# A change to a kernel

A Trainium2 kernel in Tile. Each change is traced through the code before it is run; then its result is given, and at the end why.

## The inputs

From the reference program:

~~~python
D_MODEL = 1024
BATCH = 1
SEQ = 512
DEPTH = 1
NSA_HEADS = 8
NSA_KV_HEADS = 2
NSA_HEAD_DIM = 64
NSA_GROUP = NSA_HEADS // NSA_KV_HEADS
NSA_WIDTH = NSA_HEADS * NSA_HEAD_DIM
CMP_BLOCK = 32
CMP_STRIDE = 16
SLC_BLOCK = 64
SLC_TOPK = 16
WINDOW = 512
Q_BLOCK = 128
FORCE_SCORE = 1e4
NEG_INF = -1e30
RWKV_HEADS = 8
RWKV_HEAD_DIM = 64
RWKV_WIDTH = RWKV_HEADS * RWKV_HEAD_DIM
DECAY_RANK = 64
ICLR_RANK = 64
VRES_RANK = 32
GATE_RANK = 128
LNX_EPS = 1e-5 * RWKV_HEAD_DIM
D_FF = 2816
CONV_WIDTH = 3
EPS = 1e-6
NSA_Q_COLS = NSA_WIDTH
NSA_KV_COLS = NSA_KV_HEADS * NSA_HEAD_DIM
NSA_GATE_COLS = NSA_HEADS * 3
RWKV_SPLITS = (RWKV_WIDTH, RWKV_WIDTH, RWKV_WIDTH, DECAY_RANK, ICLR_RANK, GATE_RANK)
RWKV_COLS = sum(RWKV_SPLITS)
MERGE_COLS = 2 * D_MODEL
IN_SPLITS = (NSA_Q_COLS, NSA_KV_COLS, NSA_KV_COLS, NSA_KV_COLS, NSA_KV_COLS, NSA_KV_COLS, NSA_KV_COLS, NSA_GATE_COLS, RWKV_COLS, MERGE_COLS)
IN_COLS = sum(IN_SPLITS)
N_ATT_GROUPS = 3
ATT_HEADS_PER_GROUP = 4
def setup_inputs(seed=0):
    out = dict(first_inputs(seed))
    for name, value in second_inputs(seed + 1).items():
        if name != "x":
            out[name + "_2"] = value
    return out
def setup_inputs(seed=0):
    import zlib
    import numpy as np
    out = dict(_drawn_inputs(seed))
    spreads = {}
    factors = {'qk_gain': 3.752,
     'rwkv_k_k': 14.975,
     'rwkv_ln_b': 3.709,
     'conv_b_2': 8.0,
     'mlstm_i_bias_2': 64.0,
     'ffn2_pre_g_2': 2.734,
     'ffn2_post_g_2': 3.935}
    for name, (base, spread) in spreads.items():
        noise = np.random.default_rng([zlib.crc32(name.encode()), seed]).standard_normal(out[name].shape)
        drawn = base * np.exp(spread * noise) if base else spread * noise
        out[name] = __import__('jax').numpy.asarray(drawn.astype(out[name].dtype))
    for name, factor in factors.items():
        out[name] = (out[name] * factor).astype(out[name].dtype)
    return out
~~~

## The kernel

This version passes the check below. Parts that the changes do not touch are left out, as marked.

~~~python
from contextlib import ExitStack
import numpy as np
import concourse.bass as bass
from concourse import mybir
F32 = mybir.dt.float32
F32R = mybir.dt.float32r
I32 = mybir.dt.int32
AF = mybir.ActivationFunctionType
ALU = mybir.AluOpType
AX = mybir.AxisListType
PSUM = bass.MemoryType.PSUM
DRAM = bass.MemoryType.DRAM
P = 128
T = 512
NT = 4
D = 1024
NK = 8
NEG = -1e30
NFF = 22
DECAY = float(np.float32(np.exp(np.float32(-0.5))))
W1_Q, W1_KC, W1_VC, W1_KS, W1_VS, W1_KW, W1_VW, W1_GL, W1_RW, W1_MG = (
    0, 512, 640, 768, 896, 1024, 1152, 1280, 1304, 3096)
W2_Q, W2_K, W2_V, W2_QK, W2_VM, W2_OM, W2_I, W2_F, W2_GA, W2_GM = (
    0, 1536, 3072, 4608, 6656, 7680, 8704, 8708, 8712, 9736)
def _rng(a, n=P):
    return np.arange(a, a + n)
def _weight_plan():
    plan = []
    def fm(name, cols, nk):
        for k in range(nk):
            plan.append((name, k, cols))
    def tm(name, c0, nk):
        for k in range(nk):
            plan.append((name, k, _rng(c0)))
            plan.append((name, k, _rng(c0 + P)))
# ... lines 36 to 38 left out
        for base in (4, 0, 8):
# ... lines 40 to 50 left out
    for m in range(NK):
        fm("w_out", _rng(m * P), NK)
    for m in range(NFF):
        fm("ffn_up", _rng(m * P), NK)
        fm("ffn_up", _rng(NFF * P + m * P), NK)
    for m in range(NK):
        fm("ffn_down", _rng(m * P), NFF)
    def swiglu(n):
        for m in range(NFF):
            fm(f"ffn{n}_w_gate_2", _rng(m * P), NK)
            fm(f"ffn{n}_w_up_2", _rng(m * P), NK)
        for m in range(NK):
            fm(f"ffn{n}_w_down_2", _rng(m * P), NFF)
    swiglu(1)
    for g in range(3):
        for base in (W2_Q, W2_K):
            for h in range(4):
                fm("w_in_2", _rng(base + (4 * g + h) * P), NK)
        for q in range(2):
            tm("w_in_2", W2_V + g * 512 + q * 256, NK)
    gates = -np.ones(P, int)
    gates[0:4] = _rng(W2_F, 4)
    gates[32:36] = _rng(W2_I, 4)
    fm("w_in_2", gates, NK)
# ... lines 75 to 78 left out
    for m in range(NK):
        fm("w_in_2", _rng(W2_OM + m * P), NK)
    for m in range(NK):
        fm("w_in_2", _rng(W2_GA + m * P), NK)
        fm("w_in_2", _rng(W2_GM + m * P), NK)
        fm("w_att_branch_2", _rng(m * P), 4)
        fm("w_mlstm_branch_2", _rng(m * P), NK)
    for m in range(NK):
        fm("w_out_2", _rng(m * P), NK)
    swiglu(2)
    return plan
_PLAN = _weight_plan()
NCH = (len(_PLAN) + 7) // 8
# ... lines 92 to 94 left out
    for s, (name, k, cols) in enumerate(_PLAN):
# ... lines 96 to 105 left out
def _vec_spec():
    names = [("norm_mix", 8), ("norm_ffn", 8), ("rwkv_mu", 14), ("rwkv_w0", 4), ("rwkv_a0", 4),
             ("rwkv_k_k", 4), ("rwkv_k_a", 4), ("rwkv_r_k", 4), ("qk_gain", 4), ("cmp_pe", 64),
             ("ffn_conv", 132), ("ffn1_pre_g_2", 8), ("ffn1_post_g_2", 8), ("mix_pre_g_2", 8),
             ("mix_post_g_2", 8), ("ffn2_pre_g_2", 8), ("ffn2_post_g_2", 8), ("conv_w_2", 64),
             ("conv_b_2", 16), ("mlstm_head_g_2", 8), ("if_bias", 1)]
    off, spec = 0, {}
    for n, c in names:
        spec[n] = (off, c)
        off += c
    return spec, off
_VEC, NVEC = _vec_spec()
def _pack_vecs(inp):
    out = np.zeros((P, NVEC), np.float32)
    def put(name, a):
        o, n = _VEC[name]
        out[:, o:o + n] = a.reshape(P, n)
    def col(a):
        return np.ascontiguousarray(a.reshape(-1, P).T)
# ... lines 125 to 141 left out
def _const_spec():
    names = [("ident", 128), ("pmask", 128), ("cmask", 128), ("g2mask", 128), ("rmask", 128),
             ("ones", 128), ("triu", 128), ("sel", 32), ("scan", 512), ("cadd", 128), ("cone", 128)]
    off, spec = 0, {}
    for n, c in names:
        spec[n] = (off, c)
        off += c
    return spec, off
_CST, NCST = _const_spec()
# ... lines 151 to 154 left out
    def put(name, a):
        o, n = _CST[name]
        out[:, o:o + n] = a
# ... lines 158 to 186 left out
    for g, dil in enumerate((1, 4, 16)):
# ... lines 188 to 215 left out
class Net:
    def __init__(self, tc, A, out, dbg=None, stop=None):
        self.tc, self.nc, self.A, self.out = tc, tc.nc, A, out
        self.dbg = dbg or {}
        self.stop = stop
        self.slot = 0
        self.cur = (-1, None, None)
        self.flip = 0
    def dump(self, name, ap):
        if name in self.dbg:
            d = self.dbg[name]
            if ap.dtype != F32:
                ap = ap.bitcast(F32)
            self.nc.sync.dma_start(d, ap)
    def vec(self, name, j=0, n=1):
        o, _ = _VEC[name]
        return self.vecs[:, o + j:o + j + n]
    def cst(self, name):
        o, n = _CST[name]
        return self.csts[:, o:o + n]
    def t(self, tag, bufs, shape=(P, T), dtype=F32):
        return self.ph.tile(list(shape), dtype, tag=tag, name=tag, bufs=bufs)
    def pool(self, name, space=None):
        kw = {} if space is None else {"space": space}
        return self.tc.tile_pool(name=name, bufs=1, reuse_waits="tile", **kw)
    def gx(self):
        return self.gp.tile([P, T], F32, tag="x", name="x", bufs=NK)
    def gsplit(self):
        return (self.gp.tile([P, T], F32R, tag="xh", name="xh", bufs=NK),
                self.gp.tile([P, T], F32R, tag="xl", name="xl", bufs=NK))
    def gt2(self, which, dtype=F32):
        return self.gp.tile([P, T], dtype, tag=which, name=which, bufs=NK)
    def tmp(self):
        return self.t(self.tmpt, self.ntmp)
    def stream(self, sm, tmp, ntmp):
        self.smt, self.tmpt, self.ntmp = sm, tmp, ntmp
    def small(self, n, tag, bufs=4):
        tag = f"{self.smt}_{tag}"
        return self.sp.tile([P, n], F32, tag=tag, name=tag, bufs=bufs)
    def ps(self, tag):
        tag = self.smt if tag == "sm" else tag
        return self.pp.tile([P, T], F32, tag=tag, name=tag, bufs=self.psb[tag])
    def next_slots(self, n=1):
        c, j = divmod(self.slot, 8)
        nc = self.nc
        if self.cur[0] != c:
            raw = self.wp.tile([P, 8 * P], F32, tag="wraw", name="wraw", bufs=2)
            nc.sync.dma_start(raw, self.A["wall"][c])
            hi = self.wp.tile([P, 8 * P], F32R, tag="whi", name="whi", bufs=2)
            lo = self.wp.tile([P, 8 * P], F32R, tag="wlo", name="wlo", bufs=2)
            nc.scalar.copy(hi, raw)
            nc.vector.tensor_tensor(lo, raw, hi.bitcast(F32), op=ALU.subtract)
            self.cur = (c, hi, lo)
        assert j + n <= 8
        self.slot += n
        _, hi, lo = self.cur
        return hi[:, j * P:(j + n) * P], lo[:, j * P:(j + n) * P]
    def linF(self, xs):
        nc = self.nc
        ps = self.ps("lin")
        n = len(xs)
        for k, (xh, xl) in enumerate(xs):
            wh, wl = self.next_slots()
            nc.tensor.matmul(ps, wh, xh, start=(k == 0), stop=False)
            nc.tensor.matmul(ps, wh, xl, start=False, stop=False)
            nc.tensor.matmul(ps, wl, xh, start=False, stop=(k == n - 1))
        return ps
    def linT(self, xs, sel, evac):
        nc = self.nc
        ws = [self.next_slots(2) for _ in xs]
        n = len(xs)
        for i in range(NT):
            ps = self.ps("lin")
            o = ps[:, 0:256]
            for k, (xh, xl) in enumerate(xs):
                wh, wl = ws[k]
                nc.tensor.matmul(o, sel(xh, i), wh, start=(k == 0), stop=False)
                nc.tensor.matmul(o, sel(xl, i), wh, start=False, stop=False)
                nc.tensor.matmul(o, sel(xh, i), wl, start=False, stop=(k == n - 1))
            evac(i, o)
    def evac(self, out, in_):
        self.flip ^= 1
        if self.flip:
            self.nc.scalar.copy(out, in_)
        else:
            self.nc.vector.tensor_copy(out, in_)
    def split(self, src, hi, lo):
        self.nc.scalar.copy(hi, src)
        self.nc.vector.tensor_tensor(lo, src, hi.bitcast(F32), op=ALU.subtract)
    def split_scaled(self, src, g, hi, lo):
        self.nc.scalar.activation(hi, src, AF.Copy, scale=g)
        self.nc.vector.scalar_tensor_tensor(lo, src, g, hi.bitcast(F32), op0=ALU.mult, op1=ALU.subtract)
    def rsqrt(self, a, tag="rsq"):
        nc = self.nc
        n = a.shape[-1]
        p = a.shape[0]
        y = self.small(n, tag + "y", 2)[:p]
        t = self.small(n, tag + "t", 2)[:p]
        nc.vector.tensor_scalar(y.bitcast(I32), a.bitcast(I32), -0.5, float(0x5F3759DF), op0=ALU.mult, op1=ALU.add)
        for k in range(3):
            nc.vector.tensor_tensor(t, y, y, op=ALU.mult)
            nc.vector.scalar_tensor_tensor(t, t, -0.5, a, op0=ALU.mult, op1=ALU.mult)
            nc.vector.scalar_tensor_tensor(a if k == 2 else y, t, 1.5, y, op0=ALU.add, op1=ALU.mult)
    def stat_add(self, acc, src, scale=1.0):
        nc = self.nc
        sq = self.tmp()
        nc.scalar.activation(sq, src, AF.Square, scale=scale)
        if acc is None:
            return sq
        nc.vector.tensor_tensor(sq, sq, acc, op=ALU.add)
        return sq
    def stat_cols(self, acc, mul, add, orders=(1,)):
        nc = self.nc
        no = len(orders)
        ps = self.ps("sm")
        pv = ps[:, 0:NT * 32].rearrange("p (i e) -> p i e", i=NT)
        cols = self.small(4 * no, "statc", 2)
        for oi, dil in enumerate(orders):
            for i in range(NT):
                a = acc[:, i * P:(i + 1) * P] if dil == 1 else acc[:, i::dil]
                nc.tensor.matmul(pv[:, i, :], a, self.cst("ones")[:, 0:32], start=True, stop=True)
            nc.vector.tensor_scalar(cols[:, 4 * oi:4 * oi + 4], pv[:, :, 0], mul, add, op0=ALU.mult, op1=ALU.add)
        self.rsqrt(cols)
        return cols
    def bcast_rows(self, cols, out):
        nc = self.nc
        ps = self.ps("sm")
        for i in range(NT):
            nc.tensor.transpose(ps[:, i * P:(i + 1) * P], cols[:, i:i + 1].to_broadcast([P, P]), self.cst("ident"))
        nc.scalar.copy(out, ps)
    def head_rstd(self, src, mul, add, op_max=None):
        nc = self.nc
        sq = self.tmp()
        nc.scalar.activation(sq, src, AF.Square)
        ps = self.ps("sm")
        pv = ps[:, 0:NT * 32].rearrange("p (i e) -> p i e", i=NT)
        for i in range(NT):
            nc.tensor.matmul(pv[:, i, :], sq[:, i * P:(i + 1) * P], self.cst("sel"), start=True, stop=True)
        c = self.small(8, "hrc", 3)
        cv = c.rearrange("p (i e) -> p i e", i=NT)
        if op_max is None:
            nc.vector.tensor_scalar(cv, pv[:, :, 0:2], mul, add, op0=ALU.mult, op1=ALU.add)
        else:
            nc.vector.tensor_scalar(cv, pv[:, :, 0:2], op_max, None, op0=ALU.max)
        self.rsqrt(c)
        ex = sq
        nc.vector.tensor_copy(ex.rearrange("p (i e f) -> p (i e) f", i=NT, e=2),
                              c.unsqueeze(2).to_broadcast([P, 8, 64]))
        ps2 = self.ps("sm")
        for i in range(NT):
            nc.tensor.transpose(ps2[:, i * P:(i + 1) * P], ex[:, i * P:(i + 1) * P], self.cst("ident"))
        return ps2
    def transposeF2T(self, src, out):
        ps = self.ps("sm")
        for i in range(NT):
            self.nc.tensor.transpose(ps[:, i * P:(i + 1) * P], src[:, i * P:(i + 1) * P], self.cst("ident"))
        self.evac(out, ps)
    def run(self):
        tc, nc = self.tc, self.nc
        with ExitStack() as es:
            gp = es.enter_context(tc.tile_pool(name="glob", bufs=1))
            self.sp = es.enter_context(tc.tile_pool(name="small", bufs=4))
            self.wp = es.enter_context(tc.tile_pool(name="wts", bufs=2))
            self.dr = es.enter_context(tc.tile_pool(name="dscr", bufs=1, space=DRAM))
            self.csts = gp.tile([P, NCST], F32, name="csts")
            self.vecs = gp.tile([P, NVEC], F32, name="vecs")
            self.gp = gp
            self.x = [self.gx() for _ in range(NK)]
            self.R = gp.tile([P, T], F32, name="R")
            nc.sync.dma_start(self.vecs, self.A["vecs"])
            for k in range(NK):
                (nc.scalar if k % 2 else nc.gpsimd).dma_start(self.x[k], self.A["xT"][k])
            nc.scalar.dma_start(self.csts, self.A["cst"])
            self.dv = gp.tile([P, 54], F32, name="dv")
            dv = self.dv
            nc.vector.tensor_scalar(dv[:, 0:8], self.vec("rwkv_w0", 0, 8), 0.5, None, op0=ALU.mult)
            nc.vector.tensor_scalar(dv[:, 8:12], self.vec("rwkv_k_a", 0, 4), -1.0, 1.0, op0=ALU.mult, op1=ALU.add)
            nc.vector.tensor_scalar(dv[:, 12:15], self.vec("qk_gain", 1, 3), self.vec("qk_gain", 0), None, op0=ALU.mult)
            nc.vector.tensor_scalar(dv[:, 16:24], self.vec("mlstm_head_g_2", 0, 8), 0.5, None, op0=ALU.mult)
            nc.vector.tensor_scalar(dv[:, 24:32], self.vec("mix_post_g_2", 0, 8), 0.5, None, op0=ALU.mult)
            nc.vector.tensor_scalar(dv[:, 40:54], self.vec("rwkv_mu", 0, 14), -1.0, 1.0, op0=ALU.mult, op1=ALU.add)
            ident = self.cst("ident")
            self.id2 = gp.tile([P, 64], F32, name="id2")
            nc.vector.tensor_tensor(self.id2, ident[:, 0:64], ident[:, 64:128], op=ALU.add)
            self.dM = [self.dr.tile([2, NT, P, 64], F32, name=f"dM{h}") for h in range(2)]
# ... lines 401 to 405 left out
            with self.pool("f1") as self.ph, self.pool("f1p", PSUM) as self.pp:
# ... lines 407 to 413 left out
                if self.stop == "f1":
                    return self.finish()
                acc = self.x_norm("ffn1_pre_g_2")
                self.rms_rows(acc)
                self.swiglu(acc, 1)
                if self.stop == "f2":
                    return self.finish()
                acc = self.x_norm("mix_pre_g_2")
            with self.pool("m2") as self.pm, self.pool("m2p", PSUM) as self.pp:
                self.psb = {"lin": 3, "sm": 3, "acc": 2}
                self.mixer2(acc)
                if self.stop == "m2":
                    return self.finish()
                acc = self.acc
            with self.pool("f3") as self.ph, self.pool("f3p", PSUM) as self.pp:
                self.psb = {"lin": 6, "sm": 2}
                self.stream("sm", "tmp", 6)
                self.rms_rows(acc)
                self.swiglu(acc, 2)
                self.finish()
    def x_norm(self, g):
        acc, self.xs = None, []
        for k in range(NK):
            h, l = self.gsplit()
            self.split_scaled(self.x[k], self.vec(g, k), h, l)
            self.xs.append((h, l))
            acc = self.stat_add(acc, self.x[k])
        return acc
    def rms_rows(self, acc, orders=(1,)):
        cols = self.stat_cols(acc, 1.0 / D, 1e-6, orders)
        self.R = self.gp.tile([P, T], F32, tag="R", name="R", bufs=1)
        self.bcast_rows(cols, self.R)
        return cols
    def conv_ffn(self):
        nc = self.nc
        acts = []
        for m in range(NFF):
            cs = []
            for s in range(2):
                ps = self.linF(self.xs)
                u = self.t("u", 3, (P, T + 8))
                nc.gpsimd.memset(u[:, 0:2], 0.0)
                nc.vector.tensor_tensor(u[:, 2:T + 2], ps, self.R, op=ALU.mult)
                w = lambda j: self.vec("ffn_conv", (s * NFF + m) * 3 + j)
                c = self.tmp()
                nc.scalar.activation(c, u[:, 2:T + 2], AF.Copy, scale=w(2))
                nc.vector.scalar_tensor_tensor(c, u[:, 1:T + 1], w(1), c, op0=ALU.mult, op1=ALU.add)
                nc.vector.scalar_tensor_tensor(c, u[:, 0:T], w(0), c, op0=ALU.mult, op1=ALU.add)
                cs.append(c)
            nc.scalar.activation(cs[0], cs[0], AF.Silu)
            acts.append(self.product_split(cs[0], cs[1]))
        return acts
    def product_split(self, a, b):
        nc = self.nc
        nc.vector.tensor_tensor(a, a, b, op=ALU.mult)
        hi, lo = self.t("ah", NFF, (P, T), F32R), self.t("al", NFF, (P, T), F32R)
        self.split(a, hi, lo)
        return hi, lo
    def swiglu(self, acc, n):
        nc = self.nc
        acts = []
        for m in range(NFF):
            a, b = self.tmp(), self.tmp()
            ps = self.linF(self.xs)
            nc.vector.tensor_tensor(a, ps, self.R, op=ALU.mult)
            nc.scalar.activation(a, a, AF.Silu)
            ps = self.linF(self.xs)
            nc.vector.tensor_tensor(b, ps, self.R, op=ALU.mult)
            acts.append(self.product_split(a, b))
        self.post_norm(acts, f"ffn{n}_post_g_2", self.vec(f"ffn{n}_post_g_2", 0, NK), 1.0, 0.5)
    def post_norm(self, acts, name, g, fs, rs):
        nc = self.nc
        acc, fg = None, []
        for m in range(NK):
            ps = self.linF(acts)
            f = self.gp.tile([P, T], F32, tag="xh", name="fg", bufs=NK)
            nc.scalar.activation(f, ps, AF.Copy, scale=g[:, m:m + 1])
            fg.append(f)
            acc = self.stat_add(acc, ps, fs)
        cols = self.stat_cols(acc, 1.0 / (D * rs * rs), 1e-6 / (rs * rs))
        self.R = self.gp.tile([P, T], F32, tag="R", name="R", bufs=1)
        self.bcast_rows(cols, self.R)
        for m in range(NK):
            nc.vector.tensor_tensor(fg[m], fg[m], self.R, op=ALU.mult)
            nc.vector.tensor_tensor(self.x[m], self.x[m], fg[m], op=ALU.add)
    def finish(self):
        for k in range(NK):
            self.nc.sync.dma_start(self.out[k], self.x[k])
    def mixer1(self):
        nc = self.nc
        self.orw = self.pm.tile([P, 4, T], F32, name="orw")
# ... lines 505 to 533 left out
            def front(p):
                self.stream("rw", "tmp", 5)
                st[p] = self.rwkv_in(p)
            def inv(p):
                self.stream("rc", "tmp", 5)
                self.rwkv_inv(p, st[p])
            def chain(p):
                self.stream("rc", "tmp", 5)
                self.rwkv_chain(p, st[p])
# ... lines 543 to 553 left out
        with self.pool("m1m") as self.pq, self.pool("m1np", PSUM) as self.pp:
            self.psb = {"lin": 2, "rw": 3, "np": 2, "no": 1}
            self.th = [self.pq.tile([P, T], F32, name=f"th{m}") for m in range(2 * NK)]
# ... lines 557 to 563 left out
            with self.pool("m1y") as self.ph:
                self.stream("rw", "tmp", 4)
                self.merge1()
    def shifted(self, m, tag, bufs):
        nc = self.nc
        ps = self.linF(self.xs)
        self.zps.reverse()
        zp = self.zps[0]
        nc.vector.tensor_tensor(zp[:, 1:T + 1], ps, self.R, op=ALU.mult)
        z = self.t(tag, bufs)
        nc.scalar.activation(z, zp[:, 1:T + 1], AF.Copy, scale=self.dv[:, 40 + m:41 + m])
        nc.vector.scalar_tensor_tensor(z, zp[:, 0:T], self.vec("rwkv_mu", m), z, op0=ALU.mult, op1=ALU.add)
        return z
    def rwkv_in(self, p):
        nc = self.nc
        dv = self.dv
        tmp = self.tmp
# ... lines 581 to 585 left out
        ps = self.ps("sm")
        nc.tensor.matmul(ps, self.lora[0][0:64, cs], self.zwa[0:64], start=True, stop=True)
        lw = tmp()
        nc.scalar.activation(lw, ps, AF.Tanh, bias=dv[:, p:p + 1], scale=0.5)
        nc.scalar.activation(lw, lw, AF.Copy, scale=-0.5 * DECAY, bias=-0.5 * DECAY)
# ... lines 591 to 593 left out
        G = tmp()
# ... lines 595 to 597 left out
        nc.scalar.activation(Gi, cum, AF.Exp, scale=-1.0)
        nc.vector.tensor_copy(gc, G[:, 63::64])
        nc.vector.tensor_tensor(ar[:, 1, :], zr, G, op=ALU.mult)
        ps = self.ps("sm")
        nc.tensor.matmul(ps, self.lora[0][64:128, cs], self.zwa[64:128], start=True, stop=True)
        a = tmp()
        nc.scalar.activation(a, ps, AF.Tanh, bias=dv[:, 4 + p:5 + p], scale=0.5)
        nc.scalar.activation(a, a, AF.Copy, scale=0.5, bias=0.5)
        kk = tmp()
        nc.scalar.activation(kk, zk, AF.Copy, scale=self.vec("rwkv_k_k", p))
# ... lines 608 to 616 left out
        nc.vector.tensor_tensor(kt, a, Gi, op=ALU.mult)
        def amat(src, u, tag):
            ps = self.ps("sm")
            pv = ps.rearrange("p (i e) -> p i e", i=NT)
            rows = slice(64 * u, 64 * u + 64)
            for i in range(NT):
                for c in range(2):
                    t0 = i * P + c * 64
                    nc.tensor.matmul(pv[64 * c:64 * c + 64, i, :], src[rows, t0:t0 + 64],
                                     ar[rows, :, t0:t0 + 64], start=True, stop=True)
            d = self.t(tag, 4, (P, NT, P))
            nc.vector.tensor_tensor(d, pv, self.cst("rmask").unsqueeze(1).to_broadcast([P, NT, P]), op=ALU.mult)
            return d
        AB = [amat(b, u, "AB") for u in range(2)]
        FT = self.t("FT", 2, (P, 32, 32))
        dA = self.dr.tile([2, NT, P, 64], F32, tag="dA", name="dA", bufs=2)
# ... lines 633 to 638 left out
        AK = [amat(kt, u, "AK") for u in range(2)]
        rk = tmp()
        nc.vector.scalar_tensor_tensor(rk, zr, self.vec("rwkv_r_k", p), a, op0=ALU.mult, op1=ALU.mult)
        ps = self.ps("sm")
        pv = ps[:, 0:NT * 32].rearrange("p (i e) -> p i e", i=NT)
# ... lines 644 to 648 left out
        for src, dec in ((zv, False), (ar[:, 0, :], False), (b, True), (kt, True)):
# ... lines 650 to 658 left out
    def diag(self, d, b):
        v = d.rearrange("h i (c r) x -> (h i c) r x", c=2)
        return v[:, 32 * b:32 * b + 32, 32 * b:32 * b + 32]
    def rwkv_inv(self, p, s):
        nc = self.nc
        FT, AB = s["FT"], s["AB"]
        MT = self.t("MT", 1, (P, 8, 32))
# ... lines 666 to 687 left out
        ps = self.ps("sm")
        pv = ps[:, 0:256].rearrange("p (h e) -> p h e", h=8)
# ... lines 690 to 695 left out
        ps = self.ps("sm")
        pv = ps[:, 0:256].rearrange("p (h e) -> p h e", h=8)
# ... lines 698 to 707 left out
    def rwkv_chain(self, p, s):
# ... lines 709 to 717 left out
        H = self.h0
        y = self.t("y", 1, (P, 8, 64))
        chunk = [slice(64 * c, 64 * c + 64) for c in range(2)]
        for ip in range(2):
# ... lines 722 to 735 left out
            UW = self.t("UW", 2, (P, 2, 4, 64))
            self.evac(UW, pv)
            TE = []
# ... lines 739 to 763 left out
            for n in range(4):
# ... lines 765 to 769 left out
                H = self.t("H", 5, (P, 64))
# ... lines 771 to 784 left out
        nc.vector.tensor_tensor(y, y, st.unsqueeze(2).to_broadcast([P, 8, 64]), op=ALU.subtract)
# ... lines 786 to 791 left out
        nc.vector.tensor_tensor(y, y, sv.unsqueeze(2).to_broadcast([P, 8, 64]), op=ALU.mult)
# ... lines 793 to 799 left out
        ps = self.ps("h")
# ... lines 801 to 804 left out
        ps = self.ps("h")
        lg = self.t("lg", 1, (P, P))
        nc.sync.dma_start(lg, self.A["lora"][1][:, p * P:(p + 1) * P])
        nc.tensor.matmul(ps, lg, self.sg, start=True, stop=True)
        nc.vector.tensor_tensor(yF, ps, yF, op=ALU.mult)
        self.dump(f"orw{p}", yF)
    def nsa_proj(self):
        nc = self.nc
        dv = self.dv
        tmp = self.tmp
        pt = lambda n, tag: self.pm.tile([P, T], F32, tag=tag, name=tag, bufs=n)
# ... lines 816 to 844 left out
        ps = self.linF(self.xs)
        gf = tmp()
        nc.vector.tensor_tensor(gf[0:32], ps[0:32], self.R[0:32], op=ALU.mult)
        ps = self.ps("sm")
        pv = ps[:, 0:NT * 32].rearrange("p (i e) -> p i e", i=NT)
        for i in range(NT):
            nc.tensor.transpose(pv[:, i, :], gf[0:32, i * P:(i + 1) * P], self.cst("ident")[0:32, 0:32])
        gt = self.pm.tile([P, NT, 32], F32, name="gt")
        nc.scalar.activation(gt, pv, AF.Tanh, scale=0.5)
        nc.vector.tensor_scalar(gt, gt, 0.5, 0.5, op0=ALU.mult, op1=ALU.add)
        self.nsa_in = qn, kn, vn, zc, gt
    def nsa(self):
        nc = self.nc
        dv = self.dv
        ident = self.cst("ident")
        tmp = self.tmp
        qn, kn, vn, zc, gt = self.nsa_in
        gv = gt[:, :, 0:24].rearrange("p i (h b) -> p i h b", b=3)
        self.onsF = [self.pq.tile([P, T], F32, name=f"onsF{k}") for k in range(4)]
        cmp_out = []
        for b in range(2):
            z = zc[b]
            zA = self.t("zA", 1)
            zB = self.t("zB", 1)
            pe = self.vec("cmp_pe", 32 * b, 32)
            nc.gpsimd.memset(zB[:, T - 16:T], 0.0)
            nc.vector.tensor_tensor(zA.rearrange("p (n l) -> p n l", l=16), z.rearrange("p (n l) -> p n l", l=16),
# ... lines 872 to 875 left out
            hp = self.ps("no")
# ... lines 877 to 924 left out
        for i in range(NT):
# ... lines 926 to 928 left out
            for p in range(4):
                nc.tensor.matmul(ps[:, p * 64:p * 64 + 64], qn[p][:, tk], kbd.rearrange("p a b -> p (a b)"),
                                 start=True, stop=True)
            sc = self.t("csc", 2, (P, 8, 32))
            cadd = self.cst("cadd")[:, 32 * i:32 * i + 32].unsqueeze(1).to_broadcast([P, 8, 32])
            cone = self.cst("cone")[:, 32 * i:32 * i + 32].unsqueeze(1).to_broadcast([P, 8, 32])
            nc.vector.tensor_tensor(sc, ps[:, 0:256].rearrange("p (h n) -> p h n", n=32), cadd, op=ALU.add)
            mx = self.small(8, "cmx")
            nc.vector.tensor_reduce(mx, sc, axis=AX.X, op=ALU.max)
            nc.vector.tensor_tensor(sc, sc, mx.unsqueeze(2).to_broadcast([P, 8, 32]), op=ALU.subtract)
            nc.scalar.activation(sc, sc, AF.Exp)
            lc = self.small(8, "clc")
# ... lines 941 to 954 left out
            po = self.ps("no")
# ... lines 956 to 964 left out
                po = self.ps("no")
# ... lines 966 to 998 left out
    def merge1(self):
# ... lines 1000 to 1013 left out
        ys = []
        for m in range(NK):
# ... lines 1016 to 1021 left out
            self.split(th[0], hi, lo)
            ys.append((hi, lo))
        for m in range(NK):
            ps = self.linF(ys)
            nc.vector.scalar_tensor_tensor(self.x[m], ps, 0.5, self.x[m], op0=ALU.mult, op1=ALU.add)
        self.acc = self.x_norm("norm_ffn")
    def mixer2(self, acc):
        nc = self.nc
        self.att = self.pm.tile([P, 4, T], F32, name="att")
        self.ml = self.pm.tile([P, NK, T], F32, name="mlo")
        self.stream("sm", "tmp", 4)
        with self.pool("m2a") as self.ph:
            self.rc = self.rms_rows(acc, (1, 4))
            self.attention2()
        with self.pool("m2b") as self.ph:
            self.mlstm()
        with self.pool("m2c") as self.ph:
            self.merge2()
    def attention2(self):
        nc = self.nc
        ident = self.cst("ident")
        o, _ = _CST["pmask"]
# ... lines 1044 to 1046 left out
        scale = float(128.0 ** -0.5)
        probs, stats, vals = [], [], []
        for g, dil in enumerate((1, 4, 16)):
            n = T // dil
            rope = [self.t("rope", 4) for _ in range(2)]
            for z in range(2):
                nc.gpsimd.dma_start(rope[z][0:32], self.A["rope"][g, z])
            qk = []
            for w in range(2):
                for h in range(4):
                    ps = self.linF(self.xs)
                    q = self.t("qk", 9)
                    qv = q.rearrange("p (c n) -> p n c", c=dil)
                    psv = ps.rearrange("p (n c) -> p n c", c=dil)
                    rv = self.R.rearrange("p (n c) -> p n c", c=dil)
                    nc.vector.scalar_tensor_tensor(qv, psv, scale if w == 0 else 1.0, rv, op0=ALU.mult, op1=ALU.mult)
                    sw = self.t("rt", 4)
                    nc.sync.dma_start(sw[0:16], q[16:32])
                    nc.sync.dma_start(sw[16:32], q[0:16])
                    nc.gpsimd.tensor_tensor(sw[0:32], sw[0:32], rope[1][0:32], op=ALU.mult)
                    u = self.t("rt", 4)
                    nc.vector.tensor_tensor(u[0:32], q[0:32], rope[0][0:32], op=ALU.mult)
# ... lines 1069 to 1072 left out
            for z in range(2):
# ... lines 1074 to 1076 left out
                else:
                    sel = lambda a, i: a[:, i * P:(i + 1) * P]
                    rc = self.rc[:, 0:4]
                def evac(i, ps, z=z, rc=rc):
                    nc.scalar.activation(v[:, i, z * 256:(z + 1) * 256], ps, AF.Copy, scale=rc[:, i:i + 1])
                self.linT(self.xs, sel, evac)
            if dil == 16:
                dv = self.dr.tile([T, T], F32, name="dv16")
# ... lines 1085 to 1129 left out
        ex = self.dr.tile([T, 2, 8], F32, name="dex")
# ... lines 1131 to 1151 left out
        nc.vector.tensor_tensor(cf, cf, mn.unsqueeze(1).to_broadcast([P, 3, NT, 4]), op=ALU.mult)
        ey = self.dr.tile([2, T, 4], F32, name="dey")
# ... lines 1154 to 1162 left out
            po = self.ps("acc")
# ... lines 1164 to 1205 left out
        ps = self.linF(self.xs)
# ... lines 1207 to 1209 left out
        ps = self.ps("sm")
        pv = ps[:, 0:NT * 36].rearrange("p (i e) -> p i e", i=NT)
# ... lines 1212 to 1233 left out
        for src in (lfv, ic):
# ... lines 1235 to 1242 left out
        ps = self.ps("sm")
# ... lines 1244 to 1249 left out
        nc.scalar.activation(em, mc, AF.Exp, scale=-1.0)
        ps = self.ps("sm")
# ... lines 1252 to 1254 left out
        ps = self.ps("sm")
        nc.tensor.matmul(ps[:, 0:32], self.cst("ones"), lf, start=True, stop=True)
        ft = self.t("ftot", 1, (P, NT, 4))
        nc.vector.tensor_copy(ft, ps[:, 0:16].rearrange("p (i h) -> p i h", i=NT))
        rs = self.t("rs", 1, (P, NT, 4))
        nc.vector.tensor_tensor(rs, ic, fl, op=ALU.subtract)
# ... lines 1261 to 1266 left out
        qk = []
# ... lines 1268 to 1283 left out
            def evac(i, ps, z=z):
                nc.scalar.activation(vm[i][:, z, :], ps, AF.Copy, scale=self.rc[:, i:i + 1])
# ... lines 1286 to 1317 left out
                po = self.ps("acc")
# ... lines 1319 to 1350 left out
    def merge2(self):
        nc = self.nc
        sp = []
        for src, n in ((self.att, 4), (self.ml, NK)):
# ... lines 1355 to 1360 left out
        ys = []
        for m in range(NK):
# ... lines 1363 to 1373 left out
            hi, lo = self.t("yh", 8, (P, T), F32R), self.t("yl", 8, (P, T), F32R)
            self.split(th[0], hi, lo)
            ys.append((hi, lo))
        self.post_norm(ys, "mix", self.dv[:, 24:32], 0.5, 1.0)
        self.acc = self.x_norm("ffn2_pre_g_2")
def kernel(**inputs):
    import concourse.bacc as bacc
    import concourse.tile as tile
    from concourse.bass_utils import run_bass_kernel_spmd
    arrays = _pack(inputs)
    nc = bacc.Bacc("TRN2", target_bir_lowering=False, num_devices=1)
    aps = {n: nc.dram_tensor(n, a.shape, F32, kind="ExternalInput").ap() for n, a in arrays.items()}
    out = nc.dram_tensor("out", (NK, P, T), F32, kind="ExternalOutput").ap()
    with tile.TileContext(nc) as tc:
        Net(tc, aps, out).run()
    r = run_bass_kernel_spmd(nc, [arrays], core_ids=[0])
    return np.ascontiguousarray(r.results[0]["out"].reshape(D, T).T)[None]
~~~

## The check

Each version is built for the chip and then run in the instruction-level simulator with its race detector on. The run must end, and the outputs must be finite and agree with the reference within bounds. A version can fail by a data race, a semaphore race, a deadlock, NaN or inf, wrong values, a read of memory that it has not written, or a refusal by the build. The simulator fills memory that was never written with NaN and refuses most reads of bytes that still belong to an earlier tile. Tile gives a tile its slot at its first write; tiles of one tag take their slots in the order in which the code first writes them, while other ready work may be reordered; a deadlock over slots is found when the kernel is built. The race detector takes semaphore waits and drains, with what follows from them, as order. Queue order serves between TensorE's matmuls and transposes, except in the row-tile case below; on another engine it does not order a compute instruction's write after an earlier compute instruction's read, whatever the distance. It also counts as data races, when nothing orders them, two engines on one PSUM bank and 32-partition quadrant, reads included; two matmuls from different row tiles of one tiling mode into one bank and quadrant; and two Pool instructions in which different Q7 cores both read or both write the same 16 partitions, the cores being counted from each operand's start partition. A wait on an engine's compute instruction covers its earlier compute instructions. Most reads of SBUF or PSUM bytes last written under another tensor's name are refused, padding included.

## Change 1, to the kernel above

~~~diff
--- before.py
+++ after.py
@@ -17,6 +17,7 @@
 NK = 8
 NEG = -1e30
 NFF = 22
+HALF = (slice(0, 256), slice(256, 512))
 DECAY = float(np.float32(np.exp(np.float32(-0.5))))
 W1_Q, W1_KC, W1_VC, W1_KS, W1_VS, W1_KW, W1_VW, W1_GL, W1_RW, W1_MG = (
     0, 512, 640, 768, 896, 1024, 1152, 1280, 1304, 3096)
@@ -55,15 +56,19 @@
         fm("ffn_up", _rng(NFF * P + m * P), NK)
     for m in range(NK):
         fm("ffn_down", _rng(m * P), NFF)
+    def last(name, nk, nl):
+        for m in list(range(NK)) + list(range(NK - nl, NK)):
+            fm(name, _rng(m * P), nk)
+        while len(plan) % 8:
+            plan.append((name, 0, -np.ones(P, int)))
     def swiglu(n):
-        for m in range(NFF):
+        for m in [0, 1] + list(range(NFF)):
             fm(f"ffn{n}_w_gate_2", _rng(m * P), NK)
             fm(f"ffn{n}_w_up_2", _rng(m * P), NK)
-        for m in range(NK):
-            fm(f"ffn{n}_w_down_2", _rng(m * P), NFF)
+        last(f"ffn{n}_w_down_2", NFF, 2)
     swiglu(1)
     for g in range(3):
-        for base in (W2_Q, W2_K):
+        for base in [W2_Q] * (2 if g == 0 else 1) + [W2_K]:
             for h in range(4):
                 fm("w_in_2", _rng(base + (4 * g + h) * P), NK)
         for q in range(2):
@@ -83,8 +88,7 @@
         fm("w_in_2", _rng(W2_GM + m * P), NK)
         fm("w_att_branch_2", _rng(m * P), 4)
         fm("w_mlstm_branch_2", _rng(m * P), NK)
-    for m in range(NK):
-        fm("w_out_2", _rng(m * P), NK)
+    last("w_out_2", NK, 4)
     swiglu(2)
     return plan
 _PLAN = _weight_plan()
@@ -270,15 +274,15 @@
         self.slot += n
         _, hi, lo = self.cur
         return hi[:, j * P:(j + n) * P], lo[:, j * P:(j + n) * P]
-    def linF(self, xs):
-        nc = self.nc
-        ps = self.ps("lin")
+    def linF(self, xs, tk=slice(0, T)):
+        nc = self.nc
+        ps = self.ps("lin")[:, 0:tk.stop - tk.start]
         n = len(xs)
         for k, (xh, xl) in enumerate(xs):
             wh, wl = self.next_slots()
-            nc.tensor.matmul(ps, wh, xh, start=(k == 0), stop=False)
-            nc.tensor.matmul(ps, wh, xl, start=False, stop=False)
-            nc.tensor.matmul(ps, wl, xh, start=False, stop=(k == n - 1))
+            nc.tensor.matmul(ps, wh, xh[:, tk], start=(k == 0), stop=False)
+            nc.tensor.matmul(ps, wh, xl[:, tk], start=False, stop=False)
+            nc.tensor.matmul(ps, wl, xh[:, tk], start=False, stop=(k == n - 1))
         return ps
     def linT(self, xs, sel, evac):
         nc = self.nc
@@ -316,33 +320,34 @@
             nc.vector.tensor_tensor(t, y, y, op=ALU.mult)
             nc.vector.scalar_tensor_tensor(t, t, -0.5, a, op0=ALU.mult, op1=ALU.mult)
             nc.vector.scalar_tensor_tensor(a if k == 2 else y, t, 1.5, y, op0=ALU.add, op1=ALU.mult)
-    def stat_add(self, acc, src, scale=1.0):
-        nc = self.nc
-        sq = self.tmp()
+    def stat_add(self, acc, src, scale=1.0, out=None):
+        nc = self.nc
+        sq = self.tmp()[:, 0:src.shape[-1]]
         nc.scalar.activation(sq, src, AF.Square, scale=scale)
         if acc is None:
             return sq
-        nc.vector.tensor_tensor(sq, sq, acc, op=ALU.add)
-        return sq
-    def stat_cols(self, acc, mul, add, orders=(1,)):
-        nc = self.nc
-        no = len(orders)
+        out = sq if out is None else out
+        nc.vector.tensor_tensor(out, sq, acc, op=ALU.add)
+        return out
+    def stat_cols(self, acc, mul, add, dil=1):
+        nc = self.nc
+        n = acc.shape[-1] // P
         ps = self.ps("sm")
-        pv = ps[:, 0:NT * 32].rearrange("p (i e) -> p i e", i=NT)
-        cols = self.small(4 * no, "statc", 2)
-        for oi, dil in enumerate(orders):
-            for i in range(NT):
-                a = acc[:, i * P:(i + 1) * P] if dil == 1 else acc[:, i::dil]
-                nc.tensor.matmul(pv[:, i, :], a, self.cst("ones")[:, 0:32], start=True, stop=True)
-            nc.vector.tensor_scalar(cols[:, 4 * oi:4 * oi + 4], pv[:, :, 0], mul, add, op0=ALU.mult, op1=ALU.add)
+        pv = ps[:, 0:n * 32].rearrange("p (i e) -> p i e", i=n)
+        cols = self.small(4, "statc", 4)[:, 0:n]
+        for i in range(n):
+            a = acc[:, i * P:(i + 1) * P] if dil == 1 else acc[:, i::dil]
+            nc.tensor.matmul(pv[:, i, :], a, self.cst("ones")[:, 0:32], start=True, stop=True)
+        nc.vector.tensor_scalar(cols, pv[:, :, 0], mul, add, op0=ALU.mult, op1=ALU.add)
         self.rsqrt(cols)
         return cols
     def bcast_rows(self, cols, out):
         nc = self.nc
+        n = cols.shape[-1]
         ps = self.ps("sm")
-        for i in range(NT):
+        for i in range(n):
             nc.tensor.transpose(ps[:, i * P:(i + 1) * P], cols[:, i:i + 1].to_broadcast([P, P]), self.cst("ident"))
-        nc.scalar.copy(out, ps)
+        nc.scalar.copy(out, ps[:, 0:n * P])
     def head_rstd(self, src, mul, add, op_max=None):
         nc = self.nc
         sq = self.tmp()
@@ -377,15 +382,16 @@
             self.sp = es.enter_context(tc.tile_pool(name="small", bufs=4))
             self.wp = es.enter_context(tc.tile_pool(name="wts", bufs=2))
             self.dr = es.enter_context(tc.tile_pool(name="dscr", bufs=1, space=DRAM))
-            self.csts = gp.tile([P, NCST], F32, name="csts")
+            self.csts = gp.tile([P, NCST - 256], F32, name="csts")
             self.vecs = gp.tile([P, NVEC], F32, name="vecs")
             self.gp = gp
             self.x = [self.gx() for _ in range(NK)]
-            self.R = gp.tile([P, T], F32, name="R")
+            self.R = gp.tile([P, T], F32, tag="R", name="R", bufs=1)
+            self.rc = gp.tile([P, 8], F32, name="rc")
             nc.sync.dma_start(self.vecs, self.A["vecs"])
             for k in range(NK):
                 (nc.scalar if k % 2 else nc.gpsimd).dma_start(self.x[k], self.A["xT"][k])
-            nc.scalar.dma_start(self.csts, self.A["cst"])
+            nc.scalar.dma_start(self.csts, self.A["cst"][:, 0:NCST - 256])
             self.dv = gp.tile([P, 54], F32, name="dv")
             dv = self.dv
             nc.vector.tensor_scalar(dv[:, 0:8], self.vec("rwkv_w0", 0, 8), 0.5, None, op0=ALU.mult)
@@ -415,22 +421,18 @@
                     return self.finish()
                 acc = self.x_norm("ffn1_pre_g_2")
                 self.rms_rows(acc)
-                self.swiglu(acc, 1)
+                self.swiglu(1, "mix_pre_g_2")
                 if self.stop == "f2":
                     return self.finish()
-                acc = self.x_norm("mix_pre_g_2")
             with self.pool("m2") as self.pm, self.pool("m2p", PSUM) as self.pp:
                 self.psb = {"lin": 3, "sm": 3, "acc": 2}
-                self.mixer2(acc)
+                self.mixer2()
                 if self.stop == "m2":
                     return self.finish()
-                acc = self.acc
             with self.pool("f3") as self.ph, self.pool("f3p", PSUM) as self.pp:
                 self.psb = {"lin": 6, "sm": 2}
                 self.stream("sm", "tmp", 6)
-                self.rms_rows(acc)
-                self.swiglu(acc, 2)
-                self.finish()
+                self.swiglu(2, None)
     def x_norm(self, g):
         acc, self.xs = None, []
         for k in range(NK):
@@ -439,11 +441,10 @@
             self.xs.append((h, l))
             acc = self.stat_add(acc, self.x[k])
         return acc
-    def rms_rows(self, acc, orders=(1,)):
-        cols = self.stat_cols(acc, 1.0 / D, 1e-6, orders)
+    def rms_rows(self, acc):
+        cols = self.stat_cols(acc, 1.0 / D, 1e-6)
         self.R = self.gp.tile([P, T], F32, tag="R", name="R", bufs=1)
         self.bcast_rows(cols, self.R)
-        return cols
     def conv_ffn(self):
         nc = self.nc
         acts = []
@@ -451,7 +452,7 @@
             cs = []
             for s in range(2):
                 ps = self.linF(self.xs)
-                u = self.t("u", 3, (P, T + 8))
+                u = self.t("u", 2, (P, T + 8))
                 nc.gpsimd.memset(u[:, 0:2], 0.0)
                 nc.vector.tensor_tensor(u[:, 2:T + 2], ps, self.R, op=ALU.mult)
                 w = lambda j: self.vec("ffn_conv", (s * NFF + m) * 3 + j)
@@ -469,10 +470,18 @@
         hi, lo = self.t("ah", NFF, (P, T), F32R), self.t("al", NFF, (P, T), F32R)
         self.split(a, hi, lo)
         return hi, lo
-    def swiglu(self, acc, n):
-        nc = self.nc
-        acts = []
-        for m in range(NFF):
+    def swiglu(self, n, following):
+        nc = self.nc
+        ab = [(self.tmp(), self.tmp()) for _ in range(2)]
+        for tk in HALF:
+            for a, b in ab:
+                ps = self.linF(self.xs, tk)
+                nc.vector.tensor_tensor(a[:, tk], ps, self.R[:, tk], op=ALU.mult)
+                nc.scalar.activation(a[:, tk], a[:, tk], AF.Silu)
+                ps = self.linF(self.xs, tk)
+                nc.vector.tensor_tensor(b[:, tk], ps, self.R[:, tk], op=ALU.mult)
+        acts = [self.product_split(a, b) for a, b in ab]
+        for m in range(2, NFF):
             a, b = self.tmp(), self.tmp()
             ps = self.linF(self.xs)
             nc.vector.tensor_tensor(a, ps, self.R, op=ALU.mult)
@@ -480,22 +489,48 @@
             ps = self.linF(self.xs)
             nc.vector.tensor_tensor(b, ps, self.R, op=ALU.mult)
             acts.append(self.product_split(a, b))
-        self.post_norm(acts, f"ffn{n}_post_g_2", self.vec(f"ffn{n}_post_g_2", 0, NK), 1.0, 0.5)
-    def post_norm(self, acts, name, g, fs, rs):
-        nc = self.nc
-        acc, fg = None, []
-        for m in range(NK):
+        fg = [self.t("fg", NK) for _ in range(NK)]
+        self.post_norm(acts, fg, self.vec(f"ffn{n}_post_g_2", 0, NK), 1.0, 0.5, 2, following)
+    def post_norm(self, acts, fg, g, fs, rs, nl, following):
+        nc = self.nc
+        acc = None
+        for m in range(NK - nl):
             ps = self.linF(acts)
-            f = self.gp.tile([P, T], F32, tag="xh", name="fg", bufs=NK)
-            nc.scalar.activation(f, ps, AF.Copy, scale=g[:, m:m + 1])
-            fg.append(f)
+            nc.scalar.activation(fg[m], ps, AF.Copy, scale=g[:, m:m + 1])
             acc = self.stat_add(acc, ps, fs)
-        cols = self.stat_cols(acc, 1.0 / (D * rs * rs), 1e-6 / (rs * rs))
-        self.R = self.gp.tile([P, T], F32, tag="R", name="R", bufs=1)
-        self.bcast_rows(cols, self.R)
-        for m in range(NK):
-            nc.vector.tensor_tensor(fg[m], fg[m], self.R, op=ALU.mult)
-            nc.vector.tensor_tensor(self.x[m], self.x[m], fg[m], op=ALU.add)
+        self.xs = [] if following is None else [self.gsplit() for _ in range(NK)]
+        for h, tk in enumerate(HALF):
+            a = acc[:, tk]
+            for m in range(NK - nl, NK):
+                ps = self.linF(acts, tk)
+                nc.scalar.activation(fg[m][:, tk], ps, AF.Copy, scale=g[:, m:m + 1])
+                a = self.stat_add(a, ps, fs)
+            cols = self.stat_cols(a, 1.0 / (D * rs * rs), 1e-6 / (rs * rs))
+            R = self.tmp()[:, 0:256]
+            self.bcast_rows(cols, R)
+            for k in range(NK):
+                eng = nc.vector if k % 2 else nc.gpsimd
+                eng.tensor_tensor(fg[k][:, tk], fg[k][:, tk], R, op=ALU.mult)
+                nc.vector.tensor_tensor(self.x[k][:, tk], self.x[k][:, tk], fg[k][:, tk], op=ALU.add)
+                if following is None:
+                    nc.sync.dma_start(self.out[k][:, tk], self.x[k][:, tk])
+                else:
+                    xh, xl = self.xs[k]
+                    self.split_scaled(self.x[k][:, tk], self.vec(following, k), xh[:, tk], xl[:, tk])
+            if following is None:
+                continue
+            if h == 0:
+                self.R = self.gp.tile([P, T], F32, tag="R", name="R", bufs=1)
+                self.accn = self.t("accn", 1)
+            a = None
+            for k in range(NK):
+                a = self.stat_add(a, self.x[k][:, tk], out=self.accn[:, tk] if k == NK - 1 else None)
+            cols = self.stat_cols(a, 1.0 / D, 1e-6)
+            nc.vector.tensor_copy(self.rc[:, 2 * h:2 * h + 2], cols)
+            self.bcast_rows(cols, self.R[:, tk])
+        self.slot = -(-self.slot // 8) * 8
+        if following == "mix_pre_g_2":
+            nc.vector.tensor_copy(self.rc[:, 4:8], self.stat_cols(self.accn, 1.0 / D, 1e-6, 4))
     def finish(self):
         for k in range(NK):
             self.nc.sync.dma_start(self.out[k], self.x[k])
@@ -861,6 +896,8 @@
         qn, kn, vn, zc, gt = self.nsa_in
         gv = gt[:, :, 0:24].rearrange("p i (h b) -> p i h b", b=3)
         self.onsF = [self.pq.tile([P, T], F32, name=f"onsF{k}") for k in range(4)]
+        ccst = self.t("ccst", 1, (P, 2, NT, 32))
+        nc.sync.dma_start(ccst.rearrange("p z i n -> p (z i n)"), self.A["cst"][:, NCST - 256:])
         cmp_out = []
         for b in range(2):
             z = zc[b]
@@ -930,8 +967,8 @@
                 nc.tensor.matmul(ps[:, p * 64:p * 64 + 64], qn[p][:, tk], kbd.rearrange("p a b -> p (a b)"),
                                  start=True, stop=True)
             sc = self.t("csc", 2, (P, 8, 32))
-            cadd = self.cst("cadd")[:, 32 * i:32 * i + 32].unsqueeze(1).to_broadcast([P, 8, 32])
-            cone = self.cst("cone")[:, 32 * i:32 * i + 32].unsqueeze(1).to_broadcast([P, 8, 32])
+            cadd = ccst[:, 0, i:i + 1, :].to_broadcast([P, 8, 32])
+            cone = ccst[:, 1, i:i + 1, :].to_broadcast([P, 8, 32])
             nc.vector.tensor_tensor(sc, ps[:, 0:256].rearrange("p (h n) -> p h n", n=32), cadd, op=ALU.add)
             mx = self.small(8, "cmx")
             nc.vector.tensor_reduce(mx, sc, axis=AX.X, op=ALU.max)
@@ -1025,13 +1062,12 @@
             ps = self.linF(ys)
             nc.vector.scalar_tensor_tensor(self.x[m], ps, 0.5, self.x[m], op0=ALU.mult, op1=ALU.add)
         self.acc = self.x_norm("norm_ffn")
-    def mixer2(self, acc):
+    def mixer2(self):
         nc = self.nc
         self.att = self.pm.tile([P, 4, T], F32, name="att")
         self.ml = self.pm.tile([P, NK, T], F32, name="mlo")
         self.stream("sm", "tmp", 4)
         with self.pool("m2a") as self.ph:
-            self.rc = self.rms_rows(acc, (1, 4))
             self.attention2()
         with self.pool("m2b") as self.ph:
             self.mlstm()
@@ -1052,14 +1088,24 @@
             for z in range(2):
                 nc.gpsimd.dma_start(rope[z][0:32], self.A["rope"][g, z])
             qk = []
+            if g == 0:
+                q0 = [self.t("qk", 9) for _ in range(4)]
+                for tk in HALF:
+                    for q in q0:
+                        ps = self.linF(self.xs, tk)
+                        nc.vector.scalar_tensor_tensor(q[:, tk], ps, scale, self.R[:, tk], op0=ALU.mult, op1=ALU.mult)
             for w in range(2):
                 for h in range(4):
-                    ps = self.linF(self.xs)
-                    q = self.t("qk", 9)
-                    qv = q.rearrange("p (c n) -> p n c", c=dil)
-                    psv = ps.rearrange("p (n c) -> p n c", c=dil)
-                    rv = self.R.rearrange("p (n c) -> p n c", c=dil)
-                    nc.vector.scalar_tensor_tensor(qv, psv, scale if w == 0 else 1.0, rv, op0=ALU.mult, op1=ALU.mult)
+                    if g == 0 and w == 0:
+                        q = q0[h]
+                    else:
+                        ps = self.linF(self.xs)
+                        q = self.t("qk", 9)
+                        qv = q.rearrange("p (c n) -> p n c", c=dil)
+                        psv = ps.rearrange("p (n c) -> p n c", c=dil)
+                        rv = self.R.rearrange("p (n c) -> p n c", c=dil)
+                        nc.vector.scalar_tensor_tensor(qv, psv, scale if w == 0 else 1.0, rv, op0=ALU.mult,
+                                                       op1=ALU.mult)
                     sw = self.t("rt", 4)
                     nc.sync.dma_start(sw[0:16], q[16:32])
                     nc.sync.dma_start(sw[16:32], q[0:16])
@@ -1374,8 +1420,8 @@
             hi, lo = self.t("yh", 8, (P, T), F32R), self.t("yl", 8, (P, T), F32R)
             self.split(th[0], hi, lo)
             ys.append((hi, lo))
-        self.post_norm(ys, "mix", self.dv[:, 24:32], 0.5, 1.0)
-        self.acc = self.x_norm("ffn2_pre_g_2")
+        fg = [self.ml[:, k, :] for k in range(NK)]
+        self.post_norm(ys, fg, self.dv[:, 24:32], 0.5, 1.0, 4, "ffn2_pre_g_2")
 def kernel(**inputs):
     import concourse.bacc as bacc
     import concourse.tile as tile
~~~

### Trace

**Step 1. The hunks in order.**
- `HALF`: two token slices of 256.
- `last`, `swiglu` plan and `W2_Q` plan: repeated weight slots, plus padding to a multiple of 8.
- `linF(xs, tk)`: a column slice of one "lin" bank.
- `stat_add`, `stat_cols`, `bcast_rows`: widths of 256 or 512, and `cols` from tag `statc` with 4 bufs.
- `csts`: 256 columns shorter. `R` takes tag "R", and `rc` is new in `glob`.
- `run`: new `swiglu` and `mixer2` calls; the last `finish()` is gone.
- `rms_rows` returns nothing; `u` goes from 3 bufs to 2.
- `swiglu`: m = 0, 1 by halves; `fg` is a new tag of 8.
- `post_norm`: the tail runs by halves, with residual, next norm, `R`, `rc`, `accn` and slot rounding.
- `nsa`: `ccst` is loaded from DRAM.
- `attention2`: group 0's four q tiles by halves.
- `merge2`: `fg` becomes slices of `ml`.

**Step 2. Do the weight slots match the reads?** The `swiglu` plan runs m = 0,1,0,1,2,…,21, gate then up. The kernel reads half 0 as g0,u0,g1,u1, half 1 the same, then m = 2..21. They match: 24 pairs × 16 = 384 slots.

`last(...,22,2)` gives 0..7,6,7. The kernel reads 0..5, then 6,7 for half 0 and 6,7 for half 1. That is 10×22 = 220 slots, remainder 4, so an aligned start gets 4 pad entries. `self.slot = -(-self.slot // 8) * 8` makes the same absolute rounding. Since `continue` stays inside the loop, the rounding runs for `following=None` as well.

`last("w_out_2", 8, 4)` gives 0..7,4..7; the kernel reads 0..3, 4..7, 4..7. These are 96 slots with no padding if aligned.

Group 0 plans Q,Q,K, and the kernel reads q0..q3 twice, then K. It agrees. `linT` holds 16 slots, which must be two chunks because `whi` has 2 bufs. The padding restores alignment before group 0, and 12×8 = 96 keeps it. Pad columns are all -1, a mark that `gates` already uses; the packing lines are left out.

**Step 3. `linF` by halves.** `ps` is [P,256] within one bank. The moving operand `xh[:, 256:512]` is F32R at byte 1024, element aligned. `start` is set once for that bank's group, and the halves take separate "lin" tiles. The result is an access pattern, so `ps.rearrange("p (n c) -> p n c")` and `ps[0:32]` still work at full width.

**Step 4. Do the "tmp" slots deadlock?** In `swiglu` the four tiles `ab` are written in the order a0,b0,a1,b1, all live before the first `product_split`. f3 has 6 bufs; f1's count is on a left-out line.

In `post_norm`, `acc` lives until half 1. With mixer2's 4 bufs, half 0 at m=4 has sq and `acc` live; at m=5 sq, a and `acc` make three. Then `R` joins `acc` and a. During the stats over x, the live tiles are `acc`, `R` until its eight multiplies end, a and sq: four at most. None of `R`'s readers needs a later tmp tile, so `R` frees. At k=7 sq is still a tmp, while `out=self.accn[:, tk]` takes the sum.

In half 1 the first sq may need a slot, and half 0's chain ends without it. Is `acc` a blockage by rotation? Slots come from a free pool, not a fixed ring, so a long-lived `acc` costs one slot only. No cycle appears.

**Step 5. Other tags.** "xh" and "xl" have 8 slots. New `self.xs` tiles are first written at half 0 of the tail. In f1 the old ones' last readers are the gate and up matmuls; in merge2 the printed tail works only on `ys`, tags `yh` and `yl`. `fg` no longer sits in "xh", so nothing waits on itself. "R" has one buffer: the old R's readers all precede `self.bcast_rows(cols, self.R[:, tk])`. `u` with 2 bufs: each u is consumed before the next-but-one.

**Step 6. Statistics.** `stat_cols(a,...)` with a of width 256 gives n = 2: two matmuls into columns 0:32 and 32:64, and `pv[:, :, 0]` of [P,2] into `cols`. `rsqrt` takes n = 2; its tags size to the largest user. `bcast_rows` transposes two columns and copies 256. Only written columns are read, so the half-filled tmp tiles give no NaN.

`rc[:, 0:2]` and `rc[:, 2:4]` come from halves 0 and 1; `rc[:, 4:8]` comes from `accn[:, i::4]` after the loop, when both halves of `accn` are written. This is the former layout, 4*oi. The ffn2 call overwrites `rc[:, 0:4]` after mlstm's reads, an order that Tile tracks.

Does any left-out caller use the value that `rms_rows` returned? mixer1's lines 505 to 533 are left out; the printed callers do not.

**Step 7. The tail's values and engines.** For k=0, half 0, Pool computes `fg*R` from SBUF operands at partition 0, legal because neither is PSUM. Each Q7 core keeps its own 16 partitions, so two Pool multiplies do not cross cores. DVE then adds to x, and ACT and DVE split. The Trainium skill says GpSimd and DVE may block each other over the shared port, which costs time only. The scale factors `1.0/(D*rs*rs)` are unchanged. The new split reads x after the add, as `x_norm` did. For `following=None` both halves of all eight x tiles go to `out`, replacing `finish()`.

**Step 8. `ml` as `fg`.** `ml` was read by the splits at the start of merge2, partly left out. ACT writes `ml[:, m, :]` whole for m = 0..3 and by halves for 4..7, before the multiplies. It stays under one tensor name.

**Step 9. Constants.** The spec sums to 1696 columns; `cadd` and `cone` are 1440..1695. `csts` keeps 0..1439, so `scan`, ending at 1440, survives. `ccst` receives cadd as z=0 and cone as z=1, with i then n, equal to `32*i`. `ccst[:, 0, i:i+1, :]` is [P,1,32], broadcast to [P,8,32]. Tile orders the DMA before the first read.

**Step 10. Group 0 q.** With dil = 1 the q layout is the identity; both halves are written before the `sw` DMAs. Tag `qk` still sees eight tiles of 9 bufs.

**Step 11. Space.** In f1, ah and al take 88 KiB, fg 16, accn 2, u about 4, glob about 58, wts 24: about 192 KiB plus tmp and small tiles. Six tmp bufs give about 204 of roughly 208 KiB. f1's tmp count and the small tags are left out, so a total cannot be formed; this remains the main exposure. f3 needs about 198.

**Step 12. Weighing.** No printed line gives an unordered pair, an unwritten read or a mismatched slot. The riskiest new access is the weight stream after the padded 220-slot run, closed by the rounding of `self.slot`. Next comes `acc` held across halves in 4 tmp bufs, closed by the count of four. The leftover doubts are f1's space and the unseen callers. The forecast is a pass.

Verdict before the run: it passes the check (chance of passing: 83 in 100).

### Result

The version passed the check.

## Why change 1 passed

A near version deadlocked:

~~~text
DeadlockException: Deadlock detected!
Tile whi_12090 (needed by I-12092, InstTensorCopy from kernel.py::268) is waiting for a slot of tag 'whi' (without tag= or offset=, a tile's tag is its name) of pool 'wts' (bufs=2); all of that tag's slots are held by whi_12056, whi_12084.
Tile wraw_12204 (needed by I-12205, InstDMACopy from kernel.py::265) is waiting for a slot of tag 'wraw' (without tag= or offset=, a tile's tag is its name) of pool 'wts' (bufs=2); all of that tag's slots are held by wraw_12088, wraw_12198.
[cut]
~~~

From that version to this one:

~~~diff
--- before.py
+++ after.py
@@ -60,4 +60,6 @@
         for m in list(range(NK)) + list(range(NK - nl, NK)):
             fm(name, _rng(m * P), nk)
+        while len(plan) % 8:
+            plan.append((name, 0, -np.ones(P, int)))
     def swiglu(n):
         for m in [0, 1] + list(range(NFF)):
@@ -527,4 +529,5 @@
             nc.vector.tensor_copy(self.rc[:, 2 * h:2 * h + 2], cols)
             self.bcast_rows(cols, self.R[:, tk])
+        self.slot = -(-self.slot // 8) * 8
         if following == "mix_pre_g_2":
             nc.vector.tensor_copy(self.rc[:, 4:8], self.stat_cols(self.accn, 1.0 / D, 1e-6, 4))
~~~

The weak place is `ws = [self.next_slots(2) for _ in xs]` in `linT`. It takes 16 weight slots and keeps them all through the `for i in range(NT)` loop, while tags `whi` and `wlo` have two buffers of 8 slots each. So the 16 slots must start on a multiple of 8.

The repeated tail makes `ffn1_w_down_2` 10×22 = 220 slots, remainder 4; before, it was 8×22 = 176, remainder 0. Group 0 then takes 12×8 = 96 slots and keeps the offset. Starting at offset 4, `linT` touches three chunks. The first token tile needs the third chunk, whose `hi` waits for a slot, and the first two chunks are still needed by later token tiles.

The message fits: `whi_12090` waits for a slot at a tensor copy, held by `whi_12056` and `whi_12084`. The `wraw` wait likely follows, since `wraw_12088` stays held until that copy runs.

Here `while len(plan) % 8:` pads the plan by 4, and `self.slot = -(-self.slot // 8) * 8` skips the same 4 when reading. The deciding rule, two slots per tag held until the last reader, comes from the code and the message.

On a chip. No chip run of this version is shown, and a pass in the simulator leaves that open.

The trace in hindsight. The forecast was right. Step 2 decided it: remainder 4, the 16 slots of `linT` on two chunks, and the rounding that matches the plan; step 12 named this as the riskiest place. Step 2 did not run the unpadded case to three chunks, but its reason is the right one.

Step 11's space sum rested on unprinted counts, and step 6 on unseen callers of `rms_rows`; the pass settles both for the build and the simulator. Step 8's earlier reads of `ml` also lean on left-out lines.

To carry over. When a change repeats or reorders weight blocks in a stream read in chunks of 8, recount the offset modulo 8 at every later reader that holds several chunks at once, and check that the packing plan and the reading counter are padded alike.
